# A change to a kernel

A Trainium2 kernel in Tile. Each change is traced through the code before it is run; then its result is given, and at the end why.

## The inputs

From the reference program:

~~~python
D_MODEL = 1024
BATCH = 1
SEQ = 1024
DEPTH = 1
HEAD_DIM = 64
ROPE_THETA = 10000.0
RMS_EPS = 1e-6
NEG_INF = -1e30
Q_BLOCK = 64
A_HEADS = 8
IDX_HEADS = 8
IDX_DIM = 32
DSA_TOPK_MAX = 256
B_HEADS = 8
B_KV_HEADS = 2
B_GROUP = B_HEADS // B_KV_HEADS
CMP_LEN = 32
CMP_STRIDE = 16
CMP_HIDDEN = 128
SLC_LEN = 64
SLC_TOPN = 16
WINDOW = 512
N_GROUPS = 4
EXPERTS_PER_GROUP = 8
N_EXPERTS = N_GROUPS * EXPERTS_PER_GROUP
TOP_K_INNER = 2
D_EXPERT = 256
MOE_BLOCK = 256
IN_SPLITS = (A_HEADS * HEAD_DIM, HEAD_DIM, HEAD_DIM, IDX_HEADS * IDX_DIM, IDX_DIM, IDX_HEADS,
             B_HEADS * HEAD_DIM, 6 * B_KV_HEADS * HEAD_DIM, 3 * B_HEADS, D_MODEL, D_MODEL)
IN_WIDTH = sum(IN_SPLITS)
SPLIT_POINTS = tuple(int(v) for v in np.cumsum(IN_SPLITS)[:-1])
kernel_name = "hybrid_dsa_nsa_hmoe_block"
_drawn_inputs = setup_inputs
def setup_inputs(seed: int = 0) -> dict:
    key = jax.random.key(seed)
    ks = jax.random.split(key, 24)
    def nrm(k, shape, scale):
        return jax.random.normal(k, shape, jnp.float32) * scale
    cmp_in = CMP_LEN * HEAD_DIM
    a_w = A_HEADS * HEAD_DIM
    b_w = B_HEADS * HEAD_DIM
    offs = jax.random.randint(ks[1], (BATCH, 1), 0, 1024, dtype=jnp.int32)
    return {
        "x": nrm(ks[0], (BATCH, SEQ, D_MODEL), 1.0),
        "positions": offs + jnp.arange(SEQ, dtype=jnp.int32)[None, :],
        "norm_mix": 1.0 + nrm(ks[2], (DEPTH, D_MODEL), 0.02),
        "w_in": nrm(ks[3], (DEPTH, D_MODEL, IN_WIDTH), D_MODEL ** -0.5),
        "pe_k": nrm(ks[4], (DEPTH, CMP_LEN, HEAD_DIM), 0.1),
        "w1_k": nrm(ks[5], (DEPTH, cmp_in, CMP_HIDDEN), cmp_in ** -0.5),
        "w2_k": nrm(ks[6], (DEPTH, CMP_HIDDEN, HEAD_DIM), CMP_HIDDEN ** -0.5),
        "pe_v": nrm(ks[7], (DEPTH, CMP_LEN, HEAD_DIM), 0.1),
        "w1_v": nrm(ks[8], (DEPTH, cmp_in, CMP_HIDDEN), cmp_in ** -0.5),
        "w2_v": nrm(ks[9], (DEPTH, CMP_HIDDEN, HEAD_DIM), CMP_HIDDEN ** -0.5),
        "w_br_a": nrm(ks[10], (DEPTH, a_w, D_MODEL), a_w ** -0.5),
        "w_br_b": nrm(ks[11], (DEPTH, b_w, D_MODEL), b_w ** -0.5),
        "w_out": nrm(ks[12], (DEPTH, D_MODEL, D_MODEL), D_MODEL ** -0.5),
        "norm_ffn": 1.0 + nrm(ks[13], (DEPTH, D_MODEL), 0.02),
        "w_group": nrm(ks[14], (DEPTH, D_MODEL, N_GROUPS), D_MODEL ** -0.5),
        "b_group": nrm(ks[15], (DEPTH, N_GROUPS), 0.01),
        "w_expert": nrm(ks[16], (DEPTH, D_MODEL, N_EXPERTS), D_MODEL ** -0.5),
        "b_expert": nrm(ks[17], (DEPTH, N_EXPERTS), 0.01),
        "w_gate_up": nrm(ks[18], (DEPTH, N_EXPERTS, D_MODEL, 2 * D_EXPERT), D_MODEL ** -0.5),
        "w_down": nrm(ks[19], (DEPTH, N_EXPERTS, D_EXPERT, D_MODEL), D_EXPERT ** -0.5),
        "norm_final": 1.0 + nrm(ks[20], (D_MODEL,), 0.02),
    }
def setup_inputs(seed=0):
    import zlib
    import numpy as np
    out = dict(_drawn_inputs(seed))
    spreads = {}
    factors = {'norm_mix': 3.276,
     'pe_k': 5.996,
     'b_group': 64.0,
     'b_expert': 21.233,
     'norm_final': 8.713,
     'pe_v': 5.172,
     'norm_ffn': 4.67}
    for name, (base, spread) in spreads.items():
        noise = np.random.default_rng([zlib.crc32(name.encode()), seed]).standard_normal(out[name].shape)
        drawn = base * np.exp(spread * noise) if base else spread * noise
        out[name] = jnp.asarray(drawn.astype(out[name].dtype))
    for name, factor in factors.items():
        out[name] = (out[name] * factor).astype(out[name].dtype)
    return out
~~~

## The kernel

This version passes the check below. Parts that the changes do not touch are left out, as marked.

~~~python
import math
from contextlib import ExitStack
import numpy as np
import concourse.bass as bass
import concourse.tile as tile
from concourse import mybir
from concourse.masks import make_identity
F32 = mybir.dt.float32
F32R = mybir.dt.float32r
BF = mybir.dt.bfloat16
I32 = mybir.dt.int32
U32 = mybir.dt.uint32
AF = mybir.ActivationFunctionType
OP = mybir.AluOpType
AX = mybir.AxisListType
PSUM = bass.MemoryType.PSUM
DRAM = bass.MemoryType.DRAM
P = 128
S = 1024
D = 1024
NT = S // P
KD = D // P
EPS = 1e-6
NEG = -1e30
NCAU = -2e38
SENT = -3e38
TOPK = 256
NCOUNT = 7
NCM = 7
NH, NH2 = 2, 2
NX, NXN = 4, 3
RATE = (1, 2)
# ... lines 33 to 39 stand in the diff
NCR = 10
NXG = 3
NL = 2
FMODE = "aaaaadad"
FSEQ = tuple(("ATCS".index(w[0]), int(w[1])) for w in "A0 A1 A2 T0 A3 C0 S0 T1 A4 A5 C1 S1 T2 A6 A7 C2 S2 T3 C3 S3".split())
PF = 3
LO = "dpppppp"
CP0 = 3
QND = range(8)
STO = 0
VAD = 1
FOLD = 1
NGT, NWR, NWH = 6, 2, 2
GE, WOC, WBE = "sp", 1, "sp"
DVN = (0, 1, 2)
HSP = 8
MST = 7
WHEN = (((1, 1, (0, 2)), (4, 2, (0, 1)), (5, 2, (0, 3)), (2, 1, (0, 7)), (3, 1, (1, 1)), (0, 0, (1, 5))),
        ((1, 1, (0, 2)), (4, 2, (0, 1)), (5, 2, (0, 3)), (2, 1, (0, 7)), (3, 1, (1, 1)), (0, 0, (1, 5)), (4, 1, (1, 7))))
END = ((2, 1), (5, 2), (3, 1), (4, 1), (5, 1))
NY = 2
NGH, NGL = 4, 3
NCL = 1
NCE = "pool"
GF = 4
ORDER = (2, 3, 7, 6, 5, 1, 4, 0)
HALVES = ((slice(0, 64), slice(64, 128)), (slice(64, 128), slice(0, 64)))
C_QA, C_KA, C_VA, C_QI, C_KI, C_WI = 0, 512, 576, 640, 896, 928
C_QB, C_KV, C_GB, C_GA, C_GTB, C_END = 936, 1448, 2216, 2240, 3264, 4288
TWO_PI_1, TWO_PI_2 = 6.25, 0.03125
_R = 2 * math.pi - 6.28125
TWO_PI_3 = float(np.float32(math.ldexp(round(math.ldexp(_R, 21)), -21)))
TWO_PI_4 = float(np.float32(_R - TWO_PI_3))
MAGIC = 1.5 * 2.0 ** 23
def tk_const():
    from statistics import NormalDist
    nd = NormalDist()
    o = np.zeros((P, 3, 6), np.float32)
    for t in range(2, NT):
        for p in range(P):
            n = t * P + p + 1
            z = nd.inv_cdf(1 - (TOPK - 4.5) / n)
            o[p, :, t - 2] = 1.0 / ((t + 1) * P), z, 1.0 / (n * nd.pdf(z))
    return o.reshape(P, 18)
def r32(ap):
    return ap.bitcast(F32R)
def f32(ap):
    return ap.bitcast(F32)
def emit(tc, A):
    nc = tc.nc
    es = ExitStack()
    pe, dve, act, pool, sp = nc.tensor, nc.vector, nc.scalar, nc.gpsimd, nc.sync
    def mkpool(stack, name, bufs=1, **kw):
        return stack.enter_context(tc.tile_pool(name=name, bufs=bufs, **kw))
    dram = mkpool(es, "dram", space=DRAM)
    cst = mkpool(es, "cst", side="left")
    def rsqrt(pl, out, v, w=1, bufs=2):
        i = pl.tile([P, w], I32, name="rsq_i", bufs=bufs)
        z = pl.tile([P, w], F32, name="rsq_z", bufs=bufs)
        u = pl.tile([P, w], F32, name="rsq_u", bufs=bufs)
        y = i.bitcast(F32)
        dve.tensor_scalar(i, v.bitcast(I32), 1, None, op0=OP.logical_shift_right)
        dve.tensor_scalar(i, i, -1.0, float(0x5F3759DF), op0=OP.mult, op1=OP.add)
        for it in range(2):
            if w == 1:
                dve.scalar_tensor_tensor(z, y, v, y, op0=OP.mult, op1=OP.mult)
            else:
                dve.tensor_tensor(z, y, y, op=OP.mult)
                dve.tensor_tensor(z, z, v, op=OP.mult)
            if it == 0:
                dve.tensor_scalar(u, z, 0.375, -1.25, op0=OP.mult, op1=OP.add)
                dve.tensor_tensor(u, u, z, op=OP.mult)
                dve.scalar_tensor_tensor(y, u, 1.875, y, op0=OP.add, op1=OP.mult)
            else:
                dve.tensor_scalar(u, z, -0.5, 1.5, op0=OP.mult, op1=OP.add)
                dve.tensor_tensor(out, u, y, op=OP.mult)
    st2 = cst.tile([P, 6], F32, name="st2")
    dve.memset(st2, 0.0)
    act.activation(st2, st2, AF.Square)
    ident = cst.tile([P, P], F32, name="ident")
    make_identity(nc, ident)
    identr = cst.tile([P, P], F32R, name="identr")
# ... lines 122 to 148 left out
    def load_chunk(cols, eng):
        W = sum(n for _, n in cols)
# ... lines 151 to 170 left out
    def prefetch(n=1):
        if not coming and chunks:
            coming.append(load_chunk(*chunks.pop(0)))
            coming.append(0)
            coming.append(None)
        while n and coming and coming[1] < KD // 2:
# ... lines 177 to 211 left out
    def rope(pl, out, src, t, H, half, eng=(nc.vector, nc.vector)):
# ... lines 213 to 216 left out
        a = pl.tile([P, H, 2, half], F32, name=f"ra{H}_{half}", bufs=1)
        b = pl.tile([P, H, 2, half], F32, name=f"rb{H}_{half}", bufs=1)
# ... lines 219 to 222 left out
    def list_part(pl, t, j, pos_, bufs=2):
# ... lines 224 to 247 left out
    with ExitStack() as pa:
# ... lines 249 to 252 left out
        def load_x(t):
            xt = xp.tile([P, D], F32, name="xt", bufs=NX)
            sp.dma_start(xt, A["x"][0, t * P:(t + 1) * P, :])
            xts.append(xt)
# ... lines 257 to 267 left out
            pps = ps1.tile([P, 512], F32, name="tr", bufs=2)
# ... lines 269 to 294 left out
        for g in ((0,), (1,), (2, 3), (4, 5), (6, 7)):
# ... lines 296 to 304 left out
            w_ = slice(g[0], g[-1] + 1)
            dve.tensor_scalar(rs[:, w_], ss[:, w_], 1.0 / D, EPS, op0=OP.mult, op1=OP.add)
            rsqrt(rt, rs[:, w_], rs[:, w_], len(g))
            for t in g:
# ... lines 309 to 313 left out
                tr = ps1.tile([P, 1024], F32, name="s2", bufs=2)
# ... lines 315 to 327 left out
                def post(t=t, kd=kd):
                    c = t * P
                    at = (slice(1 + c, 1 + c + P), slice(c, c + P))
                    tr = ps1.tile([P, 512], F32, name="tr", bufs=2)
                    for j in range(2):
                        pe.transpose(tr[:, j * P:(j + 1) * P], kd[:, j].rearrange("p a b -> p (a b)"), ident)
                    for h, (r, o) in enumerate(HALVES):
                        act.copy(T2[0][r, h, at[h]], tr[r, :P])
                        act.copy(T2[0][o, h, at[1 - h]], tr[r, :P])
                    for h, (r, o) in enumerate(HALVES):
                        dve.tensor_copy(T2[1][r, h, at[h]], tr[r, P:2 * P])
                        dve.tensor_copy(T2[1][o, h, at[1 - h]], tr[r, P:2 * P])
                late.append(post)
# ... lines 341 to 344 left out
    for j, nm in enumerate(("k", "v")):
        w1.append(w1p.tile([P, 16, P], F32, name=f"w1{nm}"))
# ... lines 347 to 350 left out
    for j, nm in enumerate(("k", "v")):
# ... lines 352 to 361 left out
        tr = ps1.tile([P, 512], F32, name="tr", bufs=2)
# ... lines 363 to 371 left out
        zb_ = ps1.tile([P, 512], F32, name="tr", bufs=2)
# ... lines 373 to 377 left out
        zp = ps1.tile([P, 512], F32, name="tr", bufs=2)
# ... lines 379 to 388 left out
        o2 = ps1.tile([P, 512], F32, name="tr", bufs=2)
# ... lines 390 to 401 left out
    with ExitStack() as pi:
# ... lines 403 to 409 left out
        def keys(g):
            ts_ = slice(g, g + G)
            src = kraw[:, ts_].rearrange("p t (a b) -> p t a b", a=2)
            out = ip.tile(tb, F32, name="qr")
# ... lines 414 to 424 left out
                tr = ps1.tile([P, 512], F32, name="tr", bufs=2)
# ... lines 426 to 430 left out
        for t in range(NT):
# ... lines 432 to 435 left out
            if t % G == G - 1:
                turns.append(keys(t - G + 1))
            if t == G + 1:
                late.append(turns[0])
            for j in range(2):
                if 0 <= t - CP0 - j < 2:
                    late.append(lambda t=t, j=j: (compress_pe, compress_bias)[t - CP0 - j](j))
        for j in range(2):
            late.append(lambda j=j: compress_in(j))
        late.append(turns[1])
        for j in range(2):
            late.append(lambda j=j: compress_out(j))
# ... lines 448 to 450 left out
    def index_units(ip):
        def split(t):
            r = []
            for g in range(2):
# ... lines 455 to 458 left out
                r.append(qs)
            return r
        def trans(qss):
            r = []
            for g, qs in enumerate(qss):
                qT = ip.tile([P, 4, P], F32R, name="qT", bufs=3)
                tr = ps1.tile([P, 512], F32, name="tr", bufs=2)
# ... lines 466 to 468 left out
                r.append(qT)
# ... lines 470 to 474 left out
        for t in range(2, NT):
# ... lines 476 to 478 left out
            for h in range(8):
                s2 = ps1.tile([P, 1024], F32, name="s2", bufs=2)
                for c in range(0, n, 512):
                    w_ = min(512, n - c)
                    pe.matmul(s2[:, c:c + w_], qT[h // 4][:, h % 4], kist[:, c:c + w_], start=True, stop=True)
# ... lines 484 to 506 left out
    with ExitStack() as pk:
# ... lines 508 to 511 left out
        def qstack(srcs, t, c):
            def post():
                n = len(srcs)
                tr = ps1.tile([P, 512], F32, name="tr", bufs=2)
                for j, (_, src) in enumerate(srcs):
# ... lines 517 to 520 left out
                for j, (br, _) in enumerate(srcs):
                    qTs = []
                    for x, (r, o) in enumerate(HALVES):
                        qTs.append(kq.tile([P, 2, P], F32R, name=f"qTs{x}"))
                        act.activation(qTs[x][r], trv[r, j], AF.Copy)
                    for x, (r, o) in enumerate(HALVES):
# ... lines 527 to 529 left out
            later[1].append(post)
        def kpost(kr, t):
            tr = ps1.tile([P, 512], F32, name="tr", bufs=2)
# ... lines 533 to 536 left out
            for x, (r, o) in enumerate(HALVES):
                act.activation(kB[x][r, :, 0, cs], trv[r], AF.Copy, scale=0.125)
            for x, (r, o) in enumerate(HALVES):
                dve.scalar_tensor_tensor(kB[x][r, :, 1, cs], trv[r], 0.125, f32(kB[x][r, :, 0, cs]), op0=OP.mult, op1=OP.subtract)
                (dve.tensor_copy, act.copy)[x](kB[x][o, :, :, cs], kB[x][r, :, :, cs])
        def kapost(ka, t):
            tr = ps1.tile([P, 512], F32, name="tr", bufs=2)
            pe.transpose(tr[:, :P], ka[:, t % 4 - 1:t % 4 + 1].rearrange("p a b -> p (a b)"), ident)
            cs = [slice((t - 1 + x) * P, (t + x) * P) for x in range(2)]
            for x, (r, o) in enumerate(HALVES):
                act.activation(kA[r, 0, cs[x]], tr[r, :P], AF.Copy, scale=0.125)
            for x, (r, o) in enumerate(HALVES):
                dve.scalar_tensor_tensor(kA[r, 1, cs[x]], tr[r, :P], 0.125, f32(kA[r, 0, cs[x]]), op0=OP.mult, op1=OP.subtract)
                (dve.tensor_copy, act.copy)[x](kA[o, :, cs[x]], kA[r, :, cs[x]])
        def roped(ps, t):
            qn = kq.tile([P, 4, 64], F32, name="qn", bufs=4)
            (dve.tensor_copy if t in QND else act.copy)(qn, ps[:, 0:256].rearrange("p (h d) -> p h d", h=4))
            qr = kq.tile([P, 4, 64], F32, name="qr", bufs=4)
            rope(kq, *(x.rearrange("p h (a b) -> p h a b", a=2) for x in (qr, qn)), t, 4, 32, (pool, pool, pool, pool))
            return qn, qr
        def step(t):
            for _ in range(RATE[t % 2]):
                next(units, None)
        for br, c0 in ((1, C_QB), (0, C_QA)):
            for c in range(2):
                hi, lo = next_chunk()
                for t in range(NT):
# ... lines 564 to 567 left out
                    qn, qr = roped(ps, t)
                    if STO:
                        step(t)
                    srcs = [(br, qr)]
                    if br:
                        srcs.append((2, qn))
                    qstack(srcs, t, c)
        for _ in units:
# ... lines 576 to 580 left out
        for t in range(NT):
            ps = project(t, hi, lo, 256)
            _, kr = roped(ps, t)
# ... lines 584 to 592 left out
            if t % 2:
                late.append(lambda ka=ka, t=t: kapost(ka, t))
            later[1].append(lambda kr=kr, t=t: kpost(kr, t))
        flush()
    with ExitStack() as pk:
# ... lines 598 to 601 left out
        with ExitStack() as pt:
# ... lines 603 to 605 left out
            mean, sd, th, lo_, hi_, cl, ch, cnt, t0, t1 = (sm(n) for n in
                ("mean", "sd", "th", "lo_", "hi_", "cl", "ch", "cnt", "t0", "t1"))
# ... lines 608 to 629 left out
            for it in range(NCOUNT):
# ... lines 631 to 643 left out
                if it == 0:
                    dve.tensor_scalar(t0, cnt, -mid, None, op0=OP.add)
                    dve.tensor_tensor(t1, sd, tkc[:, 2], op=OP.mult)
                    dve.tensor_tensor(t0, t0, t1, op=OP.mult)
# ... lines 648 to 650 left out
                else:
# ... lines 652 to 655 left out
                    dve.tensor_tensor(t1, hi_, lo_, op=OP.subtract)
                    dve.tensor_tensor(t1, t1, t0, op=OP.mult)
                    dve.tensor_tensor(th, lo_, t1, op=OP.add)
# ... lines 659 to 662 left out
            okp = ps1.tile([P, 512], F32, name="tr", bufs=2)
# ... lines 664 to 678 left out
                m8 = sm("m8", (P, 8), bufs=2)
                dve.max(m8, y[:, :n])
                t8 = sm("t8", (P, 8), bufs=2)
                dve.tensor_scalar(t8, i8, need[:, t - 2:t - 1], None, op0=OP.is_lt)
                dve.tensor_tensor(m8, m8, t8, op=OP.mult)
                dve.tensor_scalar(t8, t8, -1.0, -SENT, op0=OP.add, op1=OP.mult)
                dve.tensor_tensor(m8, m8, t8, op=OP.add)
                dve.match_replace(y[:, :n], m8, y[:, :n], SENT)
                dve.tensor_scalar(bias[:, soff[t]:soff[t] + n], y[:, :n], -2.5e38, NEG, op0=OP.is_gt, op1=OP.mult)
            fv = nc.values_load(flag[0:1, 0:1], engines=[mybir.EngineType.DVE], min_val=0, max_val=1)
            with tc.If(fv > 0):
                for t in range(2, NT):
                    n = (t + 1) * P
                    y = kt.tile([P, S], F32, name="y", bufs=2)
                    dve.tensor_copy(y[:, :n], sc[:, soff[t]:soff[t] + n])
                    for r in range(TOPK // 8):
                        m8 = sm("m8", (P, 8), bufs=2)
                        dve.max(m8, y[:, :n])
                        dve.match_replace(y[:, :n], m8, y[:, :n], SENT)
                    dve.tensor_scalar(bias[:, soff[t]:soff[t] + n], y[:, :n], -2.5e38, NEG, op0=OP.is_gt, op1=OP.mult)
        for c in range(8):
            hi, lo = next_chunk()
            for m in range(2):
                for n in range(2):
                    ps = ps1.tile([P, 512], F32, name="pj", bufs=2)
                    for k in range(KD):
                        mm3(ps, hi[:, k, m * P:(m + 1) * P], lo[:, k, m * P:(m + 1) * P],
                            hTh[:, k, n * 512:(n + 1) * 512], hTl[:, k, n * 512:(n + 1) * 512], k == 0, k == KD - 1)
                    prefetch()
                    gt = kq.tile([P, 512], F32, name="gt")
                    act.activation(gt, ps, AF.Sigmoid)
                    sp.dma_start(gscr[2 * c + m, :, n * 512:(n + 1) * 512], gt)
    pix.close()
    kp2 = mkpool(pm, "kp2", side="left", reuse_waits="tile")
    vB = kp2.tile([P, NT, 4, 64], F32, name="vB")
    hi, lo = next_chunk()
    for t in range(NT):
        ps = project(t, hi, lo, 256)
        pv = ps[:, :256].rearrange("p (h d) -> p h d", h=4)
        (act.copy if t % 2 else dve.tensor_copy)(vB[:, t], pv)
    flush()
    p1.close()
    pa2 = ExitStack()
    otp = mkpool(pa2, "otp", side="right", reuse_waits="tile")
    oT = [otp.tile([P, 4, S], F32, name=f"oT{b}") for b in range(2)]
    with ExitStack() as pa:
        ap_ = mkpool(pa, "ap", side="left", reuse_waits="tile")
        ps2 = mkpool(pa, "ps2", space=PSUM, reuse_waits="tile")
        cmask = ap_.tile([P, NT, 64], BF, name="cmask")
        dve.memset(cmask, 0.0)
        pool.affine_select(cmask, cmask, pattern=[[P, NT], [-16, 64]], compare_op=OP.is_ge, fill=NEG, base=-31,
                           channel_multiplier=1)
        causal = ap_.tile([P, S], BF, name="causal")
        dve.memset(causal, 0.0)
        dg = causal[:, S - P:]
        pool.affine_select(dg, dg, pattern=[[-1, P]], compare_op=OP.is_ge, fill=NEG, base=0, channel_multiplier=1)
        window = ap_.tile([P, 5 * P], BF, name="window")
        dve.tensor_copy(window, causal[:, S - 5 * P:])
        eg = window[:, :P]
        pool.affine_select(eg, eg, pattern=[[1, P]], compare_op=OP.is_gt, fill=NEG, base=0, channel_multiplier=-1)
        parts = ap_.tile([P, 2, P], BF, name="parts")
        dve.memset(parts, 1.0)
        pool.affine_select(parts[:, 0], parts[:, 0], pattern=[[1, P]], compare_op=OP.is_ge, fill=0.0, base=0, channel_multiplier=-1)
        pool.affine_select(parts[:, 1], parts[:, 1], pattern=[[-1, P]], compare_op=OP.is_gt, fill=0.0, base=0, channel_multiplier=1)
        vrow = ap_.tile([P, 1], F32, name="vrow")
        dve.memset(vrow, 1.0)
        pool.affine_select(vrow, vrow, pattern=[[0, 1]], compare_op=OP.is_ge, fill=0.0, base=-31, channel_multiplier=1)
        ev = [0]
        def evac(out, in_):
            ev[0] += 1
            if ev[0] % 2:
                act.activation(out, in_, AF.Copy)
            else:
                dve.tensor_copy(out, in_)
        CS = pool
        def flat(tr, n):
            ev[0] += 1
            h = ap_.tile([P, 512], F32, name="pth", bufs=NPT)
            return h[:n], (act.copy if EV[ev[0] % len(EV)] else dve.tensor_copy)(h[:n], tr[:n])
        def behind(i, j, sync=False):
# ... lines 759 to 769 stand in the diff
            q = ap_.tile([P, 8, P], F32R, name="q", bufs=4)
            pool.dma_start(q.rearrange("p a b -> p (a b)"), qscr[br, i])
            return q
        def stage(i, q, keys, j0, gate, masked, vidx, avf, first, last, win=False):
            n = (i - j0 + 1) * P
            fold = win and i >= 4 and FOLD
            n_ = n - P if fold else n
            pgs = {}
            st = {}
            def score(h):
                g, hh = divmod(h, 4)
                if hh == 0:
                    st[g] = (ap_.tile([P, 4], F32, name="nm", bufs=4), ap_.tile([P, 4], F32, name="sm_", bufs=4))
                nm, sm_ = st[g]
                kk = keys(h)
                cut = 384 if n == 640 else 512
                s2s = []
                for x in range(2):
                    if n_ > 512 or x == 0:
                        pg = ap_.tile([P, S], F32, name="pg", bufs=NPG)
                    if n > 512 or x == 0:
                        s2 = ps2.tile([P, 1024], F32, name="s2", bufs=2)
                    o_ = 512 * x if n <= 512 else 0
                    p0 = 512 * x if n_ <= 512 else 0
                    pgs[h + x] = pg[:, p0:p0 + n_]
                    s2s.append(s2[:, 512 - cut + o_:])
                cs = [(c, w_) for c, w_ in ((0, min(n, cut)), (cut, n - cut)) if w_ > 0]
                mm = None
                for x in range(2):
                    for c, w_ in cs:
                        mm_, mm = mm, pe.matmul(s2s[x][:, c:c + w_], q()[:, place(h + x)], kk[:, 0, j0 * P + c:j0 * P + c + w_], start=True, stop=False)
                        if mm_:
                            behind(mm, mm_)
                for c, w_ in cs:
                    for x in range(2):
                        r = slice(64 * x, 64 * x + 64)
                        mm_, mm = mm, pe.matmul(s2s[x][:, c:c + w_], q()[r, place(h + x)], kk[r, 1, j0 * P + c:j0 * P + c + w_], start=False, stop=True)
                        behind(mm, mm_)
                mask = bias[:, soff[i]:soff[i] + n] if masked else window if win and i >= 4 else causal[:, S - n:]
                if fold:
                    fr = ap_.tile([P, 2, P], F32, name="fr", bufs=1)
                    nf = ap_.tile([P, 2], F32, name="nf", bufs=2)
                    for x in range(2):
                        y = hh + x
                        dve.tensor_tensor_reduce(fr[:, x], s2s[x][:, :P], mask[:, :P], -1.0, 3e38, op0=OP.add, op1=OP.min, accum_out=nf[:, x:x + 1])
                        dve.tensor_tensor_reduce(pgs[h + x], s2s[x][:, P:n], mask[:, P:], -1.0, 3e38, op0=OP.add, op1=OP.min, accum_out=nm[:, y:y + 1])
                        dg = pgs[h + x][:, n_ - P:]
                        dve.tensor_tensor(dg, dg, fr[:, x], op=OP.min)
                    dve.tensor_tensor(nm[:, hh:hh + 2], nm[:, hh:hh + 2], nf, op=OP.min)
                for x in range(2):
                    pg, y = pgs[h + x], hh + x
                    if not fold:
                        dve.tensor_tensor_reduce(pg, s2s[x][:, :n], mask, -1.0, 3e38, op0=OP.add, op1=OP.min, accum_out=nm[:, y:y + 1])
                    act.activation(pg, pg, AF.Exp, bias=nm[:, y:y + 1], scale=-1.0, accum_out=sm_[:, y:y + 1])
                if h % NB == NB - 2:
                    hb = hh - NB + 2
                    dve.reciprocal(sm_[:, hb:hh + 2], sm_[:, hb:hh + 2])
                    for x in range(NB):
                        h_ = h - NB + 2 + x
                        g2 = 1.0 if gate is None else gat[:, i, gate * 8 + h_:gate * 8 + h_ + 1]
                        pool.tensor_scalar(pgs[h_], pgs[h_], sm_[:, hb + x:hb + x + 1], g2, op0=OP.mult, op1=OP.mult)
            def product(j):
                pts = []
                both = fold and j == i
                def transposes():
                    c = n_ - (i - j + 1) * P
                    for g in range(2):
                        tr = ps2.tile([P, 512], F32, name="tr", bufs=3)
                        for hh in range(4):
                            pe.transpose(tr[:, hh * P:(hh + 1) * P], pgs[4 * g + hh][:, c:c + P], ident)
                        if both:
                            for x in range(2):
                                h = ap_.tile([P, 512], F32, name="pth", bufs=NPT)
                                pts.append((h, dve.tensor_tensor(
                                    h.rearrange("p (a q) -> p a q", a=4), tr.rearrange("p (a q) -> p a q", a=4),
                                    parts[:, x:x + 1].to_broadcast([P, 4, P]), op=OP.mult)))
                        else:
                            pts.append(flat(tr, P))
                def matmuls():
                    if both:
                        av(avf(), lambda g: vidx(g, j0), pts[1::2], False, False)
# ... lines 851 to 857 stand in the diff
            r = {}
            def score():
                s2 = ps2.tile([P, 1024], F32, name="s2", bufs=2)
                sv = s2.rearrange("p (h x n) -> p h x n", h=8, x=2)
                for h in range(8):
                    pe.matmul(sv[:, h], q()[:, place(h)], kc[:, :, h // 4], start=h % 4 == 0, stop=False, skip_group_check=True)
                for g in range(0, 8, 4):
                    pe.matmul(sv[:, g:g + 4, 0], identb, cmask[:, i:i + 1, :].to_broadcast([P, 4, 64]),
                              start=False, stop=True, skip_group_check=True)
                pc = r["pc"] = ap_.tile([P, 8, 64], F32, name="pc", bufs=2)
                mx = ap_.tile([P, 8], F32, name="mx", bufs=2)
                act.activation(pc, sv[:, :, 1], AF.Copy)
                dve.tensor_tensor(pc, sv[:, :, 0], pc, op=OP.add)
                dve.tensor_reduce(mx, pc, axis=AX.X, op=OP.max)
                CS.tensor_tensor(pc, pc, mx[:, :, None].to_broadcast(bc), op=OP.subtract)
                act.activation(pc, pc, AF.Exp)
                dve.tensor_reduce(mx, pc, axis=AX.X, op=OP.add)
                dve.reciprocal(mx, mx)
                dve.tensor_tensor(mx, mx, gat[:, i, 0:8], op=OP.mult)
                if i == 0:
                    dve.tensor_scalar(mx, mx, vrow, None, op0=OP.mult)
                pool.tensor_tensor(pc, pc, mx[:, :, None].to_broadcast(bc), op=OP.mult)
            pts = []
            def transposes():
                for g in range(2):
                    tr = ps2.tile([P, 512], F32, name="tr", bufs=3)
                    for hh in range(4):
                        pe.transpose(tr[:64, hh * P:(hh + 1) * P], r["pc"][:, 4 * g + hh], ident)
# ... lines 886 to 892 stand in the diff
            def __call__(self):
                if self.v is None:
                    self.v = self.f()
                return self.v
        def out(b, i, avf):
            act.activation(oT[b][:, :, i * P:(i + 1) * P], avf().rearrange("p (h q) -> p h q", h=4), AF.Copy)
        stages = []
        for i in ORDER:
            qn, qr, qa = (once(lambda br=br, i=i: load_q(br, i)) for br in (2, 1, 0))
            avB, avA = (once(lambda: ps2.tile([P, 512], F32, name="av", bufs=1)) for _ in range(2))
            s1, t1 = cmp_stage(i, qn, avB)
            s2_, t2 = stage(i, qr, lambda h: kB[h // 4][:, 0], 0, 1, False, lambda g, j: vB[:, j, g, :], avB, False, False)
            stages.append(((qn, qr), s1 + s2_, t1 + t2, None))
            s3, t3 = stage(i, qr, lambda h: kB[h // 4][:, 1], max(0, i - 4), 2, False, lambda g, j: vB[:, j, 2 + g, :], avB,
                           False, True, win=True)
            stages.append(((), s3, t3, lambda i=i, a=avB: out(1, i, a)))
            s4, t4 = stage(i, qa, lambda h: kA, 0, None, i >= 2, lambda g, j: vA[:, j, :], avA, True, True)
# ... lines 910 to 939 stand in the diff
    rp = mkpool(es, "rp", side="left")
    NE = 32
    iop = rp.tile([P, P], F32, name="iop")
    pool.iota(iop, pattern=[[1, P]], base=0, channel_multiplier=0, allow_small_or_imprecise_dtypes=True)
    ioe = iop[:, :NE]
    iog = rp.tile([P, NE], F32, name="iog")
    pool.iota(iog, pattern=[[1, 4], [0, 8]], base=0, channel_multiplier=0, allow_small_or_imprecise_dtypes=True)
    tid1 = rp.tile([P, NT], F32, name="tid1")
    pool.iota(tid1, pattern=[[P, NT]], base=1, channel_multiplier=1, allow_small_or_imprecise_dtypes=True)
    pad1 = rp.tile([P, 1], F32, name="pad1")
    pool.iota(pad1, pattern=[[0, 1]], base=S + 1, channel_multiplier=1, allow_small_or_imprecise_dtypes=True)
    onesb = rp.tile([P, P], BF, name="onesb")
    dve.memset(onesb, 1.0)
    before = rp.tile([P, P], BF, name="before")
    pool.affine_select(before, onesb, pattern=[[1, P]], compare_op=OP.is_gt, fill=0.0, base=0, channel_multiplier=-1)
    asg = rp.tile([P, NT, 2, NE], F32, name="asg")
    wgt = rp.tile([P, NT, 2], F32, name="wgt")
    posn = rp.tile([P, NT, 2], F32, name="posn")
    tsum = rp.tile([P, NE], BF, name="tsum")
    dve.memset(tsum, 0.0)
    pmg = ExitStack()
    ck = mkpool(es, "ck", bufs=16, side="left", reuse_waits="tile")
    mT = [[ck.tile([P, KD, P], F32R, name="ck") for x in "hl"] for t in range(NT)]
    psm = mkpool(pmg, "psm", space=PSUM, reuse_waits="tile")
    with ExitStack() as pw:
        wb = mkpool(pw, "wb", bufs=2, side="left", reuse_waits="tile")
        oTh = [wb.tile([P, 4, S], F32R, name=f"oTh{b}", bufs=1) for b in range(2)]
        oTl = [wb.tile([P, 4, S], F32R, name=f"oTl{b}", bufs=1) for b in range(2)]
        def load_br(c, bs=(0, 1)):
            r = []
            for b in bs:
                src = A["w_br_a" if b == 0 else "w_br_b"]
                wraw = wb.tile([P, 4, P], F32, name="wraw", bufs=NWR)
                for hf in range(2):
                    dict(sp=sp, act=act, pool=pool)[WBE].dma_start(wraw[64 * hf:64 * hf + 64], dtap(src, 256 * D * hf + P * c, [[D, 64], [64 * D, 4], [1, P]]))
                wh = wb.tile([P, 4, P], F32R, name=f"wh{b}", bufs=NWH)
                wl = wb.tile([P, 4, P], F32R, name=f"wl{b}", bufs=NWH)
                for i in (act.activation(wh, wraw, AF.Copy),
                          dve.tensor_tensor(wl, wraw, f32(wh), op=OP.subtract)):
                    if c == 0:
                        pin(i)
                r.append((wh, wl))
            return r
        whl = []
        pin = tc.keep_in_program_order
        for n in (1, 0):
            ns = slice(n * 512, (n + 1) * 512)
            for b in range(2):
                if n:
                    whl += load_br(0, (b,))
                for k in range(4):
                    pin(act.activation(oTh[b][:, k, ns], oT[b][:, k, ns], AF.Copy))
                    pin(dve.tensor_tensor(oTl[b][:, k, ns], oT[b][:, k, ns], f32(oTh[b][:, k, ns]), op=OP.subtract))
        pa2.close()
        wosp = mkpool(pmg, "wosp", bufs=1, side="right", reuse_waits="tile")
        wo1 = mkpool(pmg, "wo1", bufs=2, side="right", reuse_waits="tile")
        wos = []
        def split_places(pl):
            r = [[pl.tile([P, 512], F32R, name=f"wo{n}{k}{x}", bufs=1) for k in range(4) for x in "hl"] for n in range(2)]
            return [[r[n][2 * k:2 * k + 2] for n in range(2)] for k in range(4)]
        def load_wo(pl, whs):
            k = len(wos)
            wraw = wo1.tile([P, D], F32, name="h2T", bufs=NH) if k < 6 else pl.tile([P, D], F32, name="h2", bufs=NH2)
            pool.dma_start(wraw, A["w_out"][0, k * P:(k + 1) * P, :])
            wos.append(whs[k % 4])
            for n in range(2):
                wh, wl = whs[k % 4][n]
                r = wraw[:, n * 512:(n + 1) * 512]
                act.activation(wh, r, AF.Copy)
                dve.tensor_tensor(wl, r, f32(wh), op=OP.subtract)
        whs1 = split_places(wosp)
        for c in range(8):
            if WOC <= c <= WOC + 3:
                load_wo(wo1, whs1)
            if c:
                whl = load_br(c)
            for n in (1, 0):
                ns = slice(n * 512, (n + 1) * 512)
                ts = []
                for b in range(2):
                    wh, wl = whl[b]
                    gt = wb.tile([P, 512], F32, name="gt2", bufs=NGT)
                    dict(sp=sp, act=act, pool=pool)[GE].dma_start(gt, gscr[8 * b + c, :, ns])
                    ps = psm.tile([P, 512], F32, name="ps", bufs=3)
                    for k in range(4):
                        mm3(ps, wh[:, k, :], wl[:, k, :],
                            oTh[b][:, k, ns], oTl[b][:, k, ns], k == 0, k == 3)
                    dve.tensor_tensor(gt, ps, gt, op=OP.mult)
                    ts.append(gt)
# ... lines 1029 to 1047 left out
    def load_ahead(n, eng=sp):
        for _ in range(n):
            e, c = divmod(len(ahead), 6)
            if e < NE:
                pl, nm = rings[nchunk[0] % len(rings)]
                nchunk[0] += 1
                ahead.append(load_chunk_to(pl.tile([P, 2, 512], F32, name=nm), e, c, eng))
    with ExitStack() as pw:
        wo = mkpool(pw, "wo", bufs=2, side="right", reuse_waits="tile")
        whs2 = split_places(wo)
        while len(wos) < KD:
# ... lines 1059 to 1073 left out
        def square(t, xt, n):
            if n == 0:
                S1[t] = wo.tile([P, 2], F32, name="s1")
                H2[t] = wo.tile([P, D], F32, name="h2", bufs=NH2)
            ns = slice(n * 512, (n + 1) * 512)
            act.activation(H2[t][:, ns], xt[:, ns], AF.Square, accum_out=S1[t][:, n:n + 1])
        def normed(t, xt):
# ... lines 1081 to 1083 left out
            h2, s1 = H2[t], S1[t]
            dve.tensor_tensor(s1[:, 0:1], s1[:, 0:1], s1[:, 1:2], op=OP.add)
            dve.tensor_scalar(s1[:, 0:1], s1[:, 0:1], 1.0 / D, EPS, op0=OP.mult, op1=OP.add)
            r1 = R1[t] = wo.tile([P, 1], F32, name="r1")
            rsqrt(wo, r1, s1[:, 0:1])
# ... lines 1089 to 1099 left out
            tr = psm.tile([P, 512], F32, name="tr", bufs=2)
# ... lines 1101 to 1112 left out
        def router(t):
# ... lines 1114 to 1138 left out
            ng = wo.tile([P, 2], F32, name="ng")
            dve.tensor_scalar(ng[:, 0:1], m8[:, 0:1], -1.0, None, op0=OP.mult)
            dve.tensor_scalar(ng[:, 1:2], v8[:, 0:1], -1.0, None, op0=OP.mult)
            eg = wo.tile([P, 4], F32, name="eg")
            gs = wo.tile([P, 2], F32, name="gs")
            act.activation(eg, lg[:, 0:4], AF.Exp, bias=ng[:, 0:1], accum_out=gs[:, 0:1])
            d2 = wo.tile([P, 2], F32, name="d2")
            act.activation(d2, v8[:, 0:2], AF.Exp, bias=ng[:, 1:2], accum_out=gs[:, 1:2])
# ... lines 1147 to 1150 left out
        def places(t, tt):
# ... lines 1152 to 1156 left out
            for j in range(2):
# ... lines 1158 to 1160 left out
                r.append(list_part(wo, t, j, posn[:, t, j:j + 1]))
# ... lines 1162 to 1165 left out
        X2, XT, LS, TT, RR, S1, R1, H2 = ({} for _ in range(8))
# ... lines 1167 to 1178 left out
        for t in range(NT):
# ... lines 1180 to 1185 left out
            for n in range(2):
                ps = psm.tile([P, 512], F32, name="ps", bufs=3)
                ns = slice(n * 512, (n + 1) * 512)
# ... lines 1189 to 1193 left out
                dve.tensor_tensor(xt[:, ns], ps, xt[:, ns], op=OP.add)
# ... lines 1195 to 1214 left out
    with ExitStack() as pf:
# ... lines 1216 to 1221 left out
        for i in range(NXG):
            xg = ft.tile([P, D], F32, name=f"xg{i}", bufs=1)
            pool.memset(xg, 0.0)
            xgs.append(xg)
# ... lines 1226 to 1233 left out
                tr = psf.tile([P, 512], F32, name="tr", bufs=2)
# ... lines 1235 to 1259 left out
            tr = psf.tile([P, 512], F32, name="at", bufs=2)
# ... lines 1261 to 1265 left out
        def down(aT, dn, w):
            y = ft.tile([P, D], F32, name="y", bufs=NY)
            for n in range(2):
                yp = psf.tile([P, 512], F32, name="yp", bufs=2)
                ns = slice(n * 512, (n + 1) * 512)
                for k in range(2):
                    pe.matmul(yp, aT[:, k], dn[k][:, n], start=k == 0, stop=k == 1)
                if n:
                    act.activation(y[:, ns], yp, AF.Copy, scale=w)
                else:
                    dve.tensor_scalar(y[:, ns], yp, w, None, op0=OP.mult)
# ... lines 1277 to 1281 left out
        def rounds():
# ... lines 1283 to 1287 left out
            with tc.For_i(0, nr, 1):
# ... lines 1289 to 1303 left out
                with tc.For_i(0, NE, 1) as e:
                    W = []
                    for c in range(6):
                        w = load_chunk_to(ft.tile([P, 2, 512], F32, name="y", bufs=NY), e, c)
                        W.append(split(w) if c < 4 else w)
# ... lines 1309 to 1323 left out
        def load_acc():
            xts = [big("x") for _ in range(NT)]
# ... lines 1326 to 1328 left out
        def final(xts, add=None):
# ... lines 1330 to 1341 left out
            def root(b):
                s1 = s1s[b]
                q = r1s[b] = ft.tile([P, 2], F32, name="rs_q", bufs=4)
                pin(dve.tensor_scalar(s1, s1, 1.0 / D, EPS, op0=OP.mult, op1=OP.add))
                pin(act.activation(q, s1, AF.Sqrt))
            def factors(b):
                s1, q = s1s[b], r1s[b]
# ... lines 1349 to 1351 left out
                pin(dve.tensor_tensor(z, z, s1, op=OP.mult))
# ... lines 1353 to 1367 left out
        def keep():
            e, _, dn = late_[1]
            w = lwt[:, col[e]]
            yh, yl = kept[e] = big("yh", F32R), big("yl", F32R)
            for n in range(2):
                yp = psf.tile([P, 512], F32, name="yp", bufs=2)
                ns = slice(n * 512, (n + 1) * 512)
                for k in range(2):
                    pe.matmul(yp, late_[2][:, k], dn[k][:, n], start=k == 0, stop=k == 1)
                act.activation(yh[:, ns], yp, AF.Copy, scale=w)
                dve.scalar_tensor_tensor(yl[:, ns], yp, w, f32(yh[:, ns]), op0=OP.mult, op1=OP.subtract)
        def finish():
# ... lines 1380 to 1384 left out
            def add(t, xt):
                for n in range(2):
                    ns = slice(n * 512, (n + 1) * 512)
                    ps = psf.tile([P, 512], F32, name=("u", "tr")[n], bufs=2)
                    ys = [(sels[e], y) for e, yy in kept.items() for y in yy]
                    for k, (sel, y) in enumerate(ys):
                        pe.matmul(ps, sel[:, t * P:(t + 1) * P], y[:, ns], start=k == 0, stop=k == len(ys) - 1)
                    tc.keep_in_program_order(dve.tensor_tensor(xt[:, ns], ps, xt[:, ns], op=OP.add))
# ... lines 1393 to 1406 left out
        def down_late():
            if late_[1]:
                e, _, dn = late_[1]
# ... lines 1410 to 1429 left out
        for e in range(NE):
            load_ahead(6)
            if e == NE - GF:
                gfin = big("gfin")
                row = io_s = big("iota")
                pool.memset(row, 0.0)
                sp.dma_start(row[0:1, :], dtap(A["norm_final"], 0, [[0, 1], [1, D]]))
                for n in range(2):
                    gp = psf.tile([P, 512], F32, name="at", bufs=2)
                    ns = slice(n * 512, (n + 1) * 512)
                    pe.matmul(gp, ident[:, 0:1].to_broadcast([P, P]), row[:, ns], start=True, stop=True)
                    act.copy(gfin[:, ns], gp)
# ... lines 1442 to 1447 left out
            sg = up(late_[0], [halves.pop((e, c)) for c in range(4)], lambda c: between(e, c))
# ... lines 1449 to 1467 left out
~~~

## The check

Each version is built for the chip and then run in the instruction-level simulator with its race detector on. The run must end, and the outputs must be finite and agree with the reference within bounds. A version can fail by a data race, a semaphore race, a deadlock, NaN or inf, wrong values, a read of memory that it has not written, or a refusal by the build. The simulator fills memory that was never written with NaN and refuses most reads of bytes that still belong to an earlier tile. Tile gives a tile its slot at its first write; tiles of one tag take their slots in the order in which the code first writes them, while other ready work may be reordered; a deadlock over slots is found when the kernel is built.

## Change 1, to the kernel above

~~~diff
--- before.py
+++ after.py
@@ -33,7 +33,6 @@
 RK = 69
 MSE = None
 EV = (1, 0)
-HELD = 0
 NPG = 18
 NPT = 4
 NB = 4
@@ -759,11 +758,15 @@
             cl = mybir.DependencyClass
             tc.add_manual_dep(i.ins, j.ins.name, mybir.DependencyInfo(cl.Sync if sync else cl.NoSync, mybir.DependencyReason.DATA),
                               reason="side by side")
+        row = []
         def av(av, v, pts, first, last):
             a = pe.matmul(av[:64, :], v(0), pts[0][0], start=first, stop=last)
-            behind(a, pts[1][1], True)
+            for j, sync in row:
+                if j is not pts[0][1]:
+                    behind(a, j, sync)
             b = pe.matmul(av[64:, :], v(1), pts[1][0], start=first, stop=last)
             behind(b, a)
+            row[:] = [(b, False)]
         def place(h):
             return h // 4 * 4 + h % 2 * 2 + h % 4 // 2
         def load_q(br, i):
@@ -851,7 +854,7 @@
                         av(avf(), lambda g: vidx(g, j), pts[::2], False, last)
                     else:
                         av(avf(), lambda g: vidx(g, j), pts, first and j == j0, last and j == i)
-                return transposes, matmuls
+                return transposes, matmuls, pts
             return ([lambda h=h: score(h) for h in range(0, 8, 2)], [product(j) for j in range(j0 + (1 if fold else 0), i + 1)])
         def cmp_stage(i, q, avf):
             bc = [P, 8, 64]
@@ -886,7 +889,7 @@
                     pts.append(flat(tr, 64))
             def matmuls():
                 av(avf(), lambda g: vc[:, g], pts, True, False)
-            return [score], [(transposes, matmuls)]
+            return [score], [(transposes, matmuls, pts)]
         class once:
             def __init__(self, f):
                 self.f, self.v = f, None
@@ -910,30 +913,30 @@
             stages.append(((qa,), s4, t4, lambda i=i, a=avA: out(0, i, a)))
         prev, fin = [], None
         stages.append(((), [], [], None))
-        held = []
-        def unhold(n):
-            while len(held) > n:
-                held.pop(0)()
         for x, (_, su, tu, f) in enumerate(stages):
             for nx in stages[x:x + 2]:
                 for q in nx[0]:
                     q()
-            ns, nt = len(su), len(prev)
-            m = max(ns, nt)
+            groups = [prev[k:k + 2] for k in range(0, len(prev), 2)]
+            ns, ng = len(su), len(groups)
+            m = max(ns, ng)
             a = b = 0
             for k in range(m):
-                if (k + 1) * nt // m > b:
-                    prev[b][0]()
-                    held.append(prev[b][1])
+                group = []
+                if (k + 1) * ng // m > b:
+                    group = groups[b]
                     b += 1
+                for u in group:
+                    u[0]()
                 while a < (k + 1) * ns // m:
                     su[a]()
                     a += 1
-                unhold(HELD)
+                row[:] = [(p[1], True) for u in group for p in u[2]]
+                for u in group:
+                    u[1]()
             if fin:
-                held.append(fin)
+                fin()
             prev, fin = tu, f
-        unhold(0)
     pm.close()
     acc = dram.tile([S, D], F32, name="acc")
     h2s = dram.tile([S, D], F32, name="h2s")
~~~

### Trace

1. The diff, hunk by hunk.
 - Constants: `HELD = 0` goes. `NPT = 4`, `NPG = 18`, `NB = 4` stay.
 - `av`: new list `row` of (instruction, sync) pairs. The first matmul `a` now gets an edge from every entry of `row` except its own operand's copy; before, it had one sync edge from `pts[1][1]`. After `b`, `row` becomes `[(b, False)]`. Touches PSUM tag `av` (bufs=1) and SBUF tag `pth`.
 - `product` returns a third element, its list `pts`.
 - `cmp_stage` returns the same third element.
 - Driver: `held`/`unhold` go. `prev` is cut into groups of two units; a group runs all its transposes, then score units, then fills `row` with all copies of the group (sync True), then runs its matmuls. `fin()` runs at once. Touches tags `tr` (bufs=3), `pth` (bufs=NPT), `pg` (bufs=NPG), `av`.

2. `HELD` and `unhold`: is a use left behind? Every printed use of `HELD`, `held` and `unhold` is in the removed lines. With `HELD = 0` the old loop ran each unit's matmuls in the same trip as its transposes. That pairing is what goes: formerly one unit's `pth` tiles were live in program order, now two units'.

3. The name `row`: does a closure lose it? `av` uses `row[:] = ...`, which is item assignment, so `row` stays the enclosing function's variable. Much later `row = io_s = big("iota")` rebinds it in the same function, but by then the driver loop has ended and `av` is not called again. Closed.

4. Contents of `pts` when `row` is filled. `flat` returns `h[:n], (act.copy if ... )(...)`, a pair of tile and instruction. In the `both` branch `pts.append((h, dve.tensor_tensor(...)))` is the same kind of pair. The lists are filled by `u[0]()`, and the comprehension over `u[2]` runs afterwards, so `p[1]` is always an instruction already traced. Closed.

5. Last and first trips of the driver. x=0: `prev` is empty, `ng` = 0, `m = ns`, `group = []`, so `row` becomes empty and no matmul runs. Final stage: `su` is empty, `m = ng`, one group per k, and `while a < 0` does nothing. For i=2, stage 0 has tu = cmp + products j=0..2 = 4 units, 2 groups; the next stage's su has 4 units, so m=4 and groups start at k=1 and k=3. Every group is reached, since (k+1)*ng//m reaches ng at k=m-1 and rises by at most one each trip. `fin` follows the last matmuls. Closed.

6. Tag `tr`, bufs=3. A group of two plain units writes 4 `tr` tiles before its matmuls. Does the fourth stall for ever? Each `tr` is read only by its copies: one `flat`, or two multiplies when `both`. Those copies need a `pth` slot but no matmul of this group as long as `pth` has room. So `tr` turns over if `pth` does, and the question passes to `pth`.

7. Tag `pth`, bufs=4, for a plain group. Each plain unit writes two `pth` (g=0 and g=1), so two units write four: exactly four slots. The first of them waits for the previous group's matmuls, which do not depend on this group. `a` of the first unit waits on the three other copies, all of which have slots. A cmp unit also writes two. So i=2 and i=3, in which no fold occurs (`i >= 4` fails), get through.

8. Tag `pth` for a folded window stage. `fold = win and i >= 4 and FOLD`, with `FOLD = 1`. `ORDER` is (2, 3, 7, ...), so i=7 is the first. Its window call has `j0 = max(0, 3) = 3`, and products run `range(j0 + 1, i + 1)` = 4, 5, 6, 7: four units, so groups (4, 5) and (6, 7). For j=7, `both = fold and j == i` holds, and for each of two g the loop `for x in range(2)` takes a `pth`: four tiles. j=6 takes two. The group (6, 7) therefore writes six `pth` before any of its matmuls, in code order:
 - p1, p2: unit 6, g=0 and g=1;
 - p3, p4: unit 7, g=0, x=0 and x=1;
 - p5, p6: unit 7, g=1, x=0 and x=1.

9. Can p5 find a slot? With four slots, p1 to p4 occupy all of them once group (4, 5) has released its own. p5's first write needs p1 (or another of the four) released. Can the scheduler pull unit 6's matmuls forward, since other ready work may be reordered? p1's reader is `a = pe.matmul(av[:64, :], v(0), pts[0][0], ...)` of unit 6, p2's is `b` of unit 6. p3 and p4 are read by unit 7's two `av` calls through `pts[::2]` and `pts[1::2]`.

10. The edges on that `a`. Just before the matmuls `row[:] = [(p[1], True) for u in group for p in u[2]]` holds the writes of p1 to p6. In `av`, `for j, sync in row: if j is not pts[0][1]: behind(a, j, sync)` gives unit 6's `a` edges from the writes of p2, p3, p4, p5 and p6. `behind(i, j, ...)` is used as "i after j": the old line `behind(a, pts[1][1], True)` put `a` after its partner's copy. So `a` must follow the writes of p5 and p6. `b` follows `a` by `behind(b, a)`, and unit 7's matmuls come after that `b` through `row[:] = [(b, False)]`.

11. Closing the loop: p5's write waits for a slot; any of p1 to p4 is released only by unit 6's `a` or `b` or by unit 7's matmuls; all of those wait on p5's write. Does any other reader or tile of the tag break this? `pth` is taken only in `flat` and in the `both` branch, and slots of one tag go in code order, so p5 cannot take another place. The cycle is independent of the schedule.

12. Remaining places. `pg`: at most 16 tiles for two stages of 8 at n_ > 512, plus turnover, against 18; the transposes that release them are still traced before the matmuls. `av` keeps start at the first unit and stop at the last, since unit order is unchanged. No new operand reaches a different engine. A PSUM order question does not arise ahead of the cycle, as the Trainium skill (PSUM) lets matmul writes land in issue order.

13. Weighing: steps 8 to 11 give a certain cycle at the folded window of i=7, and it recurs at i=6, 5 and 4. Nothing else found fails earlier. A slot cycle is found when the kernel is built, so the forecast is a deadlock over the `pth` slots.

Verdict before the run: it deadlocks (chance of passing: 4 in 100).

### Result

The version deadlocked.

~~~text
DeadlockException: Deadlock detected!
Tile pth_7133 (needed by I-7134, InstTensorTensor from kernel.py::846) is waiting for a slot of tag 'pth' (without tag= or offset=, a tile's tag is its name) of pool 'ap' (bufs=4); all of that tag's slots are held by pth_7110, pth_7117, pth_7124, pth_7126.
Tile q_7995 (needed by I-7996, InstDMACopy from kernel.py::774) is waiting for a slot of tag 'q' (without tag= or offset=, a tile's tag is its name) of pool 'ap' (bufs=4); all of that tag's slots are held by q_7014, q_7395, q_7628, q_7630.
Tile tr_7201 (needed by I-7202, InstMatmult from kernel.py::842) is waiting for a slot of tag 'tr' (without tag= or offset=, a tile's tag is its name) of pool 'ps2' (bufs=3); all of that tag's slots are held by tr_7128, tr_7187, tr_7194.
Tile s2_7598 (needed by I-7600, InstMatmult from kernel.py::803) is waiting for a slot of tag 's2' (without tag= or offset=, a tile's tag is its name) of pool 'ps2' (bufs=2); all of that tag's slots are held by s2_7544, s2_7545.
Tile pg_7543 (needed by I-7557, InstCustomDveAnt from kernel.py::818) is waiting for a slot of tag 'pg' (without tag= or offset=, a tile's tag is its name) of pool 'ap' (bufs=18); all of that tag's slots are held by pg_7018, pg_7020, pg_7062, pg_7064, pg_7089, pg_7091, pg_7137, pg_7139, pg_7217, pg_7219, pg_7266, pg_7268, pg_7321, pg_7323, pg_7369, pg_7371, pg_7427, pg_7482.
If the tiles on a line above must be live at the same time, raise bufs= for their tag or give some of them another tag.
  line 1467, in kernel: with tile.TileContext(nc, schedule_with_timeline_sim=True) as tc:
~~~

## Trying a fix

Steps 8 to 11 found it: pth_7133, wanted by the multiply at line 846, is p5; the holders pth_7110, pth_7117, pth_7124 and pth_7126 are p1 to p4. The other message lines queue behind it. The folded group needs six slots, against bufs=4.

~~~diff
--- before.py
+++ after.py
@@ -34,6 +34,6 @@
 MSE = None
 EV = (1, 0)
-NPG = 18
-NPT = 4
+NPG = 17
+NPT = 6
 NB = 4
 NCR = 10
~~~

Six slots hold the two plain and four folded tiles, so every wait in `row` points to a copy that can run. Two more `pth` tiles take 4 KiB per partition, and one `pg` fewer returns 4 KiB, so the pool keeps its size. Two stages hold at most 16 `pg` tiles, against 17. The remaining risk is an ordering fault from the new `row` edges that the deadlock hid. Chance of passing: 86 in 100.

The patched version passed the check.

The run confirms that with `NPT = 6` and `NPG = 17` the kernel builds and passes the check; the patched version was not run on a chip. The patch cures the fault and keeps the change whole, giving up one `pg` slot for running ahead. Whether `NPG = 18` would also fit beside `NPT = 6` was not tested. The line that forms `groups` is another place to mend: the folded unit could stand alone, needing four slots by the same count.

## Why change 1 failed

The rule is the one stated under the check: a tag's tiles take their slots at their first writes, in code order, while other ready work may be reordered. A write that waits for a slot may therefore stand ahead, in the code, of the reader that frees one; it deadlocks when every reader that could free a slot must itself wait for that write, as the edges from `row` made unit 6's `a` wait for p5. Before the change, each unit ran its matmuls in the trip of its own transposes, and even the folded unit needed only four `pth` tiles, which `NPT = 4` gave.

On a chip. The build stops while the instructions are being ordered, so no program exists and nothing reaches a chip.

The trace in hindsight. Steps 8 to 11 decided it: the count for units 6 and 7, then the edges on unit 6's `a`. Recounted: i=6, 5 and 4 also have four products each, and the last pair again needs six tiles, so the claim in step 13 that the cycle recurs holds by the code, though the build of the failing version reported only one stuck `pth` tile. The direction of `behind` was inferred from its use in `av`; the result agrees with it. The patched version keeps the pairs and the edges and passes, which bears out that the slot count was the fault. The doubt about `tr` in step 6 is settled as described there: its turnover depends on `pth`.

To carry over. When a change makes several units write their tiles before any of them is consumed, and ties the first consumer to every write of the group, count the tiles of each tag for the widest unit (here the folded one, four `pth`) and compare the group's sum with the tag's slots.
